# A change to a kernel

A Trainium2 kernel in raw Bass. Each change is traced through the code before it is run; then its result is given, and at the end why.

## The inputs

From the reference program:

~~~python
D_MODEL = 1024
BATCH = 1
SEQ = 512
DEPTH = 2
CHUNK = 64
Q_BLOCK = 128
N_MIXERS = 2
SB_HEADS = 16
SB_HEAD_DIM = D_MODEL // SB_HEADS
DIFF_HEADS = 8
DIFF_HEAD_DIM = D_MODEL // (2 * DIFF_HEADS)
DIFF_V_DIM = 2 * DIFF_HEAD_DIM
ROPE_THETA = 500000.0
ROT_DIM = DIFF_HEAD_DIM // 4
D_FF = -(-8 * D_MODEL // (3 * 256)) * 256
EPS = 1e-6
NEG_INF = -1e30
N_SB = (DEPTH + 1) // 2
N_DIFF = DEPTH // 2
DEPTH_2 = 1
NORM_EPS = 1e-6
POOL_WINDOWS = (2, 4, 8, 16)
POOL_GROUPS = 4
POOL_WIDTH = D_MODEL // 2
POOL_GROUP_DIM = POOL_WIDTH // POOL_GROUPS
ATTN_HEADS = 8
ATTN_HEAD_DIM = 64
ATTN_WIDTH = ATTN_HEADS * ATTN_HEAD_DIM
SSD_HEAD_DIM = 64
SSD_WIDTH = D_MODEL
SSD_HEADS = SSD_WIDTH // SSD_HEAD_DIM
SSD_GROUPS = 2
SSD_STATE = 128
SSD_CONV = 4
SSD_CHUNK = 128
SSD_CONV_CH = SSD_WIDTH + 2 * SSD_GROUPS * SSD_STATE
N_BRANCH = 3
FFN_DIM = 2816
FFN_CONV = 3
IN_TOTAL = sum(IN_SPLITS)
_drawn_inputs = setup_inputs
def setup_inputs(seed=0):
    out = dict(first_inputs(seed))
    for name, value in second_inputs(seed + 1).items():
        if name != "x":
            out[name + "_2"] = value
    return out
def setup_inputs(seed=0):
    import zlib
    import numpy as np
    out = dict(_drawn_inputs(seed))
    spreads = {}
    factors = {'q_norm': 4.804,
     'k_norm': 4.826,
     'lambda_k1': 175.104,
     'lambda_q2': 6.997,
     'lambda_k2': 8.0,
     'sub_norm': 4.884,
     'norm_mix_2': 4.574,
     'ssd_conv_b_2': 6.147,
     'ssd_norm_2': 23.5,
     'norm_ffn_2': 6.045,
     'ffn_conv_b_2': 6.19,
     'norm_final_2': 25.535,
     'lambda_q1': 64.0,
     'ssd_d_2': 64.0,
     'pool_scale_2': 2.715}
    for name, (base, spread) in spreads.items():
        noise = np.random.default_rng([zlib.crc32(name.encode()), seed]).standard_normal(out[name].shape)
        drawn = base * np.exp(spread * noise) if base else spread * noise
        out[name] = jnp.asarray(drawn.astype(out[name].dtype))
    for name, factor in factors.items():
        out[name] = (out[name] * factor).astype(out[name].dtype)
    return out
~~~

## The kernel

This version passes the check below. Parts that the changes do not touch are left out, as marked.

~~~python
import numpy as np
import concourse.bass as bass
from concourse import mybir
from contextlib import ExitStack
P = 128
SEQ = 512
DM = 1024
KT = DM // P
DFF = 2816
FT = DFF // P
NB = SEQ // P
HIDE = -float(2 ** 100)
# ... lines 13 to 17 left out
CREDIT = 2
TABLES = ["ident", "ones", "ones64"]
EXACT = ["neg_from", "neg_before", "keep_ssd", "pick"]
MASKS = ["ident", "hide_sb", "hide_diff", "hide_causal"]
# ... lines 22 to 25 left out
T_SIGN = T_HALF_PI + 1
T_EXACT = T_SIGN + 1
# ... lines 28 to 62 left out
R_ANORM, R_FNORM, R_MNORM, R_FNORM2, R_FINAL = 0, 16, 32, 40, 48
R_PSCALE, R_SCW, R_SCB, R_SNORM = 56, 60, 108, 120
R_FCW, R_FCB, R_QN, R_KN, R_SUB = 128, 260, 304, 305, 306
R_ALL = 307
class At:
    def __init__(self, first, reg=None, step=0):
        self.first, self.reg, self.step = first, reg, step
    def __add__(self, k):
        return At(self.first + k, self.reg, self.step)
    def of(self, times, plus=0):
        k = times * self.first + plus
        return k if self.reg is None else self.reg * (times * self.step) + k
    @property
    def slot(self):
        return self.first % 2
    def half(self):
        return At(self.first // 2, self.reg, self.step // 2)
    def ds(self, size=1):
        return bass.ds(self.of(size), size)
    def ds_from(self, first):
        return bass.ds(self.of(1, first), 1)
    def scale(self, m):
        return At(self.first * m, self.reg, self.step * m)
class Steps:
    def __init__(self, eng, sem, start):
        self.eng, self.sem, self.start, self.n = eng, sem, start, 0
# ... lines 89 to 103 left out
def three_blocks(nc, tables, x, positions, attn_norm, w_in, w_out, q_norm, k_norm, lambda_q1, lambda_k1,
# ... lines 105 to 116 left out
    R_INIT, R_WO, R_DN = 0, [8, 24, 40], [16, 32, 48]
    G_AFTER_WO, G_AFTER_DN = [R_FNORM, R_FNORM + 8, R_FNORM2], [R_ANORM + 8, R_MNORM, R_FINAL]
    ctx = ExitStack()
    with ctx:
        def sem(name):
            return ctx.enter_context(nc.semaphore(name))
# ... lines 123 to 127 left out
        xT = fixed("xT", [P, KT, SEQ])
        h_hi_at = top[0]
        h_hi = fixed("h_hi", [P, KT, SEQ], f32r)
        h_lo = fixed("h_lo", [P, KT, SEQ], f32r)
# ... lines 132 to 134 left out
        tab = fixed("tab", [P, T_EXACT])
        exact = fixed("exact", [P, len(EXACT) * P], f32r)
        masks = fixed("masks", [P, len(MASKS) * P], bf16)
        vec = fixed("vec", [P, R_ALL + 1])
        rsB = fixed("rsB", [P, SEQ])
        sq = fixed("sq", [P, SEQ])
        sq_sum = fixed("sq_sum", [P, SEQ])
# ... lines 142 to 148 left out
        def place(at):
            at = [arena0 + at]
            def new(name, shape, dt=f32):
                t = nc.alloc_sbuf_tensor_at(name, shape, dt, offset=at[0])
                at[0] += 4 * int(np.prod(shape[1:])) + 31 & ~31
                assert at[0] <= nc.sbuf_usable_end, (name, at[0], nc.sbuf_usable_end)
                return t
            return new
        new = place(0)
        x_tok = new("x_tok", [P, NB, DM])
# ... lines 159 to 165 stand in the diff
        qb = [new(f"qb{s}", [P, SEQ]) for s in range(2)]
        kb = [new(f"kb{s}", [P, SEQ]) for s in range(2)]
        vf = new("vf", [P, SEQ])
# ... lines 169 to 172 left out
        soft_t = new("soft_t", [P, 2, sum(SPAN)])
        soft = new("soft", [P, 2, sum(SPAN)])
        soft_hi = new("soft_hi", [P, 2, sum(SPAN)], f32r)
        soft_lo = new("soft_lo", [P, 2, sum(SPAN)], f32r)
        wgt = new("wgt", [P, 2, sum(SPAN)])
        new = place(mix0)
# ... lines 179 to 187 left out
        new = place(0)
# ... lines 189 to 191 left out
        new = place(48 * 1024)
        y_raw = new("y_raw", [P, KT, SEQ])
        new = place(64 * 1024)
        pad = [new(f"pad{s}", [P, 16 + SEQ]) for s in range(3)]
        pdev, pout = new("pdev", [P, SEQ]), new("pout", [P, SEQ])
        new = place(64 * 1024)
# ... lines 198 to 203 left out
        new = place(32 * 1024)
        fprobT = new("fprobT", [P, 2, NB, SEQ])
        new = place(64 * 1024)
# ... lines 207 to 217 left out
        new = place(32 * 1024)
# ... lines 219 to 222 left out
        new = place(91 * 1024)
        fd_z, fd_l = new("fd_z", [48, SEQ]), new("fd_l", [48, SEQ])
        fd_0, fd_c = new("fd_0", [48, SEQ]), new("fd_c", [48, SEQ])
        new = place(103 * 1024)
        grs = [new(f"grs{g}", [P, SEQ]) for g in range(2)]
        new = place(107 * 1024)
        c_fox, c_ssd = new("c_fox", [P, SEQ], f32r), new("c_ssd", [P, SEQ], f32r)
        new = place(109 * 1024)
        w7_hi = [new(f"w7_hi{f}", [P, P], f32r) for f in range(2)]
        w7_lo = [new(f"w7_lo{f}", [P, P], f32r) for f in range(2)]
        new = place(111 * 1024)
        dtT = new("dtT", [P, 2, NB, 16])
        cT = new("cT", [P, NB, 16])
        new = place(64 * 1024)
# ... lines 237 to 239 left out
        new = place(107 * 1024)
        g_sig.append(new("g_sig1", [P, SEQ]))
        m_sum = new("m_sum", [P, SEQ])
        new = place(88 * 1024)
        out_tok = new("out_tok", [P, NB, DM])
        new = place(105 * 1024)
        rs_tok = new("rs_tok", [P, NB])
        new = place(96 * 1024)
        cpad = [new(f"cpad{s}", [P, 2 + SEQ]) for s in range(2)]
        cout = [new(f"cout{s}", [P, SEQ]) for s in range(2)]
        new = place(0)
# ... lines 251 to 257 left out
        S2 = [ctx.enter_context(nc.psum_tensor(f"S{s}", [P, 2, SEQ], f32)) for s in range(2)]
        S = [S2[s // 2][:, s % 2, :] for s in range(4)]
        ob = ctx.enter_context(nc.psum_tensor("ob", [P, SEQ], f32))
        misc = ctx.enter_context(nc.psum_tensor("misc", [P, SEQ], f32))
        second_half = (ob, lin[(V_DN[2] + KT - 2) % 2], lin[(V_DN[2] + KT - 1) % 2], misc)
        def table(name):
            n = TABLES.index(name)
            return tab[:, n * P:(n + 1) * P]
        def table_r(name):
            n = EXACT.index(name)
            return exact[:, n * P:(n + 1) * P]
# ... lines 269 to 278 stand in the diff
        lin_done = sem("lin_done")
        evac = sem("evac")
# ... lines 281 to 287 stand in the diff
        stored = sem("stored")
        sp_turn = sem("sp_turn")
        sb_z, sb_soft_t, sb_soft, sb_exp_in = sem("sb_z"), sem("sb_soft_t"), sem("sb_soft"), sem("sb_exp_in")
# ... lines 291 to 308 left out
        exact_done = sem("exact_done")
        prep, prep_act = sem("prep"), sem("prep_act")
        wo_row, wo_done = sem("wo_row"), sem("wo_done")
        ff_silu, ff_step = sem("ff_silu"), sem("ff_step")
        def out_bank(l, f):
            return {2: (misc, S[0])[l], 3: (S[0], S[1])[l]}.get(f, lin[(V_WO[l] + f) % 2])
# ... lines 315 to 318 left out
        def _(sp):
            N_SETUP = [0]
            def setup(dst, src, to=setup_in):
                sp.dma_start(dst, src).then_inc(to, 16)
                N_SETUP[0] += 1
            def load(u, w, col, kt0=0, kts=KT):
                sp.wait_ge(lo_ready, u.of(1, 1))
                if kts == 4:
# ... lines 327 to 337 stand in the diff
                             (R_FINAL, 8, norm_final_2.rearrange("(k p) -> k p", p=P)),
                             (R_PSCALE, 4, pool_scale_2.rearrange("l (k p) -> (l k) p", p=P)),
                             (R_SCW, 48, ssd_conv_w_2[0].rearrange("j (k p) -> (j k) p", p=P)),
                             (R_SCB, 12, ssd_conv_b_2.rearrange("l (k p) -> (l k) p", p=P)),
                             (R_SNORM, 8, ssd_norm_2.rearrange("l (k p) -> (l k) p", p=P))):
                setup(rows[0][r0:r0 + n, :], v, rows_in)
            fcw = ffn_conv_w_2[0].rearrange("j (k p) -> (j k) p", p=P)
            setup(rows[1][:, :], fcw[0:P, :], rows_in)
            setup(rows[2][0:4, :], fcw[P:P + 4, :], rows_in)
            setup(rows[2][4:48, :], ffn_conv_b_2.rearrange("l (k p) -> (l k) p", p=P), rows_in)
            for half in range(2):
# ... lines 349 to 360 stand in the diff
            setup(cols[32:48, C_A:C_A + 1], ssd_a_log_2[0].rearrange("(h o) -> h o", o=1))
            setup(skip[:, :], ssd_d_2[0].partition_broadcast(P))
            assert N_SETUP[0] == ROWS_IN + SETUPS
            def qkv(layer, pairs, w, u0, cols):
                def one(n, last=None, loaded=0):
                    for j, c in enumerate(cols[loaded:], loaded):
                        load(n.scale(3) + (u0 + j), w, n.of(P, c))
# ... lines 368 to 370 left out
                by_two(sp, pairs, one, 0 if u0 else 2)
            def tiles(n, w, u0):
                def one(f, last=None):
                    load(f + u0, w, f.of(P))
# ... lines 375 to 391 left out
            if until == 3:
# ... lines 393 to 396 left out
                sp.wait_ge(lo_ready, u.of(1, 1))
                for c, x0, n, s_in in ((0, X_F, 8, fd_in), (32, X_DT, 16, raw_in[u.slot])):
                    sp.dma_start(raw[u.slot][:, :, c:c + n], kview(w2)[:, :, x0:x0 + n]).then_inc(s_in, 16)
# ... lines 400 to 413 left out
                for b in range(NB):
                    sp.wait_ge(fin_first, b + 1)
                    sp.wait_ge(fin_second, b + 1)
                    sp.dma_start(out[0, P * b:P * b + P, :], out_tok[:, b, :]).then_inc(stored, 16)
                sp.wait_ge(stored, 64)
                return
            sp.wait_ge(resid, 3 * (R_DN[until - 1] + 8))
            sp.dma_start(out.rearrange("o (k p) t -> p (o k) t", p=P), xT[:, :, :]).then_inc(stored, 16)
            sp.wait_ge(stored, 16)
        @block.scalar
        def _(act):
            act.sem_inc(sq_ready, CREDIT)
            act.sem_inc(sb_w, CREDIT)
            act.sem_inc(df_ors, CREDIT)
            def hi(u):
                act.wait_ge(raw_in[u.slot], u.half().of(16, 16))
                act.wait_ge(lin_done, u.of(1, 1))
                act.activation(w_hi[u.slot][:, :, :], raw[u.slot][:, :, :], ACT.Copy).then_inc(hi_ready, 1)
            def squares(v, r):
                act.wait_ge(evac, v.of(1, 1 + CREDIT))
                act.wait_ge(sq_sums, r.of(1, 2))
                act.activation(sq[:, :], xt[r.slot][:, :], ACT.Square).then_inc(sq_ready, 1)
            def token_scale(n, u=None):
                if u is not None:
                    hi(At(u + 1))
                if n:
                    act.wait_ge(ss_done, n)
                act.activation(rsB[:, :], misc[:, :], ACT.Ln, scale=1.0 / DM, bias=eps_col).then_inc(rs_ready, 1)
                act.wait_ge(rs_ready, 2 * n + 1)
                act.activation(rsB[:, :], rsB[:, :], ACT.Exp, scale=-0.5).then_inc(rs_ready, 1)
            def rotary_and_exps():
# ... lines 445 to 452 left out
                act.activation(lam_sum[:, :], lam_sum[:, :], ACT.Exp).then_inc(prep_act, 1)
                act.activation(cols[32:48, C_A:C_A + 1], cols[32:48, C_A:C_A + 1], ACT.Exp).then_inc(prep_act, 1)
            def stick_breaking(u0):
                def soften(n, g):
# ... lines 457 to 461 left out
                    act.activation(soft_j, soft_j, ACT.Exp, scale=-1.0).then_inc(sb_soft_t, 1)
                    act.wait_ge(sb_soft_t, t.of(3, 2))
                    act.activation(soft_j, soft_j, ACT.Ln, bias=1.0).then_inc(sb_soft_t, 1)
                def weights(n, g):
                    t, j = n.scale(4) + g, NB - 1 - g
                    act.wait_ge(sb_exp_in, t.of(1, 1))
                    act.activation(wgt[:, :, OFF[j]:OFF[j] + SPAN[j]], S2[g % 2][:, :, 0:SPAN[j]], ACT.Exp).then_inc(sb_w, 1)
# ... lines 469 to 493 left out
            def differential(u0, v0):
                def exps(n, i):
                    N = P * (i + 1)
                    act.wait_ge(df_max, n.of(12, 3 * i + 3))
                    for m in range(2):
                        act.activation(prob[i % 2][m][:, 0:N], S[2 * (i % 2) + m][:, 0:N], ACT.Exp,
                                       bias=dmax[:, i % 2, m:m + 1], scale=q_inv[n.slot][:, i, m:m + 1], accum_out=dsum[:, i % 2, m:m + 1]).then_inc(df_p, 1)
# ... lines 501 to 608 left out
            def decays():
                act.wait_ge(fd_step, FD_SUMS)
                for c in range(NB):
                    act.activation(fd_l[32:48, P * c:P * c + P], fd_c[32:48, P * c:P * c + P], ACT.Exp, scale=-1.0,
                                   bias=fd_c[32:48, P * c + P - 1:P * c + P]).then_inc(fd_dec, 1)
            def forgetting():
                def exps(n, i):
                    N, t = P * (i + 1), 4 * n + i
                    act.wait_ge(fx_max, 2 * t + 2)
                    for a in range(2):
                        act.activation(fprob[i % 2][:, a, 0:N], S2[i % 2][:, a, 0:N], ACT.Exp, bias=fmax[:, i, a:a + 1],
                                       accum_out=fsum[:, i, a:a + 1]).then_inc(fx_p, 1)
                def keep(n, i):
# ... lines 622 to 625 left out
                    act.activation(fprobT[:, :, 0:i + 1, P * i:P * i + P],
                                   S2[i % 2][:, :, 0:P * (i + 1)].rearrange("p a (j c) -> p a j c", c=P),
                                   ACT.Copy).then_inc(fx_copied, 1)
# ... lines 629 to 657 left out
            def ssd():
# ... lines 659 to 661 left out
                def silu_z(n):
                    act.wait_ge(evac, V_SSD + 2 * n + 2 + CREDIT)
                    act.activation(zs[n % 2][:, :], z_raw[:, :], ACT.Silu).then_inc(sd_z, 1)
                def group_log(g):
                    act.wait_ge(sd_gs, 4 * g + 4)
                    act.activation(grs[g][:, :], S[3][:, :], ACT.Ln, scale=1.0 / 512, bias=eps_col).then_inc(sd_grs, 1)
                def group_root(g):
                    act.wait_ge(sd_grs, 2 * g + 1)
                    act.activation(grs[g][:, :], grs[g][:, :], ACT.Exp, scale=-0.5).then_inc(sd_grs, 1)
# ... lines 671 to 674 left out
                for n in range(KT):
                    hi(At(U_SSD + 2 * n + 3))
                    for a in range(2):
                        act.wait_ge(sd_dec, 2 * n + a + 1)
                        act.activation(E[a][:, :], S[a][:, :], ACT.Exp).then_inc(sd_E, 1)
                    for a in range(2):
                        for c in range(NB):
                            k = slice(P * c, P * c + P)
                            act.activation(L[a][:, k], S[a][:, k], ACT.Relu, scale=-1.0,
                                           bias=cT[:, c, 2 * n + a:2 * n + a + 1]).then_inc(sd_gap, 1)
                        act.wait_ge(sd_gap, NB * (2 * n + a + 1))
                        act.activation(L[a][:, :], L[a][:, :], ACT.Exp, scale=-1.0).then_inc(sd_L, 1)
# ... lines 687 to 693 left out
                    else:
                        act.wait_ge(evac, V_MRG + 1 + CREDIT)
# ... lines 696 to 699 left out
                    act.activation(y_sq[:, :], y_raw[:, n, :], ACT.Square).then_inc(sd_sq, 1)
# ... lines 701 to 704 left out
            def merge():
                def one(f, last, first=False):
                    for b in range(3):
# ... lines 708 to 712 left out
                        act.wait_ge(evac, f.of(6, V_MRG + 2 * b + 1 + CREDIT))
                        act.activation(g_sig[b % 2][:, :], g_raw[b % 2][:, :], ACT.Sigmoid).then_inc(mg_sig, 1)
                        if first and b == 1:
                            for n in range(4, KT):
                                act.wait_ge(sd_post, POST_SCALED[n])
                                act.activation(ys_hi[:, n, :], y_raw[:, n, :], ACT.Copy).then_inc(sd_hi, 1)
# ... lines 719 to 721 left out
            def conv_swiglu(u0):
# ... lines 723 to 725 left out
                    hi(f.scale(2) + (u0 + 2))
                    act.wait_ge(cv_step, f.of(6, FFCV + 3))
                    act.activation(gate_s[:, :], cout[0][:, :], ACT.Silu).then_inc(ff_silu, 1)
# ... lines 729 to 750 stand in the diff
                else:
                    differential(U_QKV[l], V_QKV[l])
                residual_begun(U_WO[l], V_WO[l], R_WO[l])
                token_scale(2 * l + 1, U_FF[l])
# ... lines 755 to 758 left out
                token_scale(2 * l + 2, None if end else (U_QKV[1], U_POOL)[l])
            if until == 3:
# ... lines 761 to 775 left out
                act.activation(rs_tok[:, :], misc[:, 0:16 * NB:16], ACT.Ln, scale=1.0 / DM, bias=eps_col).then_inc(rs_ready, 1)
                act.wait_ge(rs_ready, 13)
                act.activation(rs_tok[:, :], rs_tok[:, :], ACT.Exp, scale=-0.5).then_inc(rs_ready, 1)
                act.wait_ge(rs_ready, 14)
                for b in range(NB):
                    act.wait_ge(fin_tr, b + 1)
                    act.activation(out_tok[:, b, 0:SEQ], S[b][:, :], ACT.Copy, scale=rs_tok[:, b:b + 1]).then_inc(fin_first, 1)
        @block.vector
        def _(dve):
            dve.sem_inc(evac, CREDIT)
            dve.sem_inc(lo_ready, CREDIT)
# ... lines 787 to 801 left out
            def residual_tile(v, u, f, r, gain, last):
                dve.wait_ge(sq_ready, r.of(1, 1))
# ... lines 804 to 806 left out
            def residual_sum(acc, f, r):
                dve.tensor_tensor(xt[r.slot][:, :], acc[:, :], xT[:, f.ds(), :], ALU.add).then_inc(evac, 1)
            def residual_rest(v, f, r, gain, last):
# ... lines 810 to 818 left out
                if not last:
                    dve.wait_ge(sq_ready, r.of(1, 1 + CREDIT))
                    dve.wait_ge(sq_sums, r.of(1, 2))
                    dve.tensor_tensor(sq_sum[:, :], sq_sum[:, :], sq[:, :], ALU.add).then_inc(sq_sums, 1)
            def residual(v0, u0, r0, gain, per=1):
                if r0 > KT:
                    dve.wait_ge(ss_done, r0 // KT - 1)
                dve.memset(sq_sum[:, :], 0.0).then_inc(sq_sums, 1)
# ... lines 827 to 837 left out
            def residual_begun(l, gain):
# ... lines 839 to 841 left out
                dve.memset(sq_sum[:, :], 0.0).then_inc(sq_sums, 1)
                def take(f):
# ... lines 844 to 847 left out
                    dve.tensor_tensor(xT[:, f, :], out_bank(l, f)[:, :], xT[:, f, :], ALU.add).then_inc(evac, 1)
                def rest(f):
# ... lines 850 to 852 left out
                    dve.tensor_scalar(h_hi[:, f, :], xT[:, f, :], g, None, ALU.mult).then_inc(resid, 2)
                    dve.wait_ge(resid, 3 * r + 2)
                    dve.scalar_tensor_tensor(h_lo[:, f, :], xT[:, f, :], g, h_hi[:, f, :].bitcast(f32), ALU.mult,
                                             ALU.subtract).then_inc(resid, 1)
                    if f < KT - 1:
                        dve.wait_ge(sq_ready, r + 1 + CREDIT)
                        dve.wait_ge(sq_sums, r + 2)
                        dve.tensor_tensor(sq_sum[:, :], sq_sum[:, :], sq[:, :], ALU.add).then_inc(sq_sums, 1)
# ... lines 861 to 877 left out
            def stick_breaking(u0, v0):
                def qkv_tile(n, j):
                    v = n.scale(3) + (v0 + j)
                    leave(v, n.scale(3) + (u0 + j))
                    dst = (qb[n.slot], kb[n.slot], vf)[j]
                    dve.scalar_tensor_tensor(dst[:, :], lin[v.slot][:, :], 0.125 if j == 0 else 1.0, rsB[:, :],
                                             ALU.mult, ALU.mult).then_inc(evac, 1)
# ... lines 885 to 909 left out
                def pair(n, last):
# ... lines 911 to 919 left out
                    if not last:
                        qkv_tile(n + 1, 0)
                        split(u + 2)
                        qkv_tile(n + 1, 1)
                    softplus(n, 3)
                    split(u + 3)
                    if not last:
                        softplus(n + 1, 0)
                        qkv_tile(n + 1, 2)
                    output(n)
                    if not last:
                        values(n + 1)
                split(At(u0))
                split(At(u0 + 1))
# ... lines 934 to 943 stand in the diff
                split(At(u0 + 3))
                finish_preparing()
                by_two(dve, KT, pair)
            def differential(u0, v0):
                def maxima(n, i):
                    s = Steps(dve, df_max, n.scale(12) + 3 * i)
                    dve.wait_ge(df_z, n.of(4, i + 1))
                    for m in range(2):
                        s.did(dve.tensor_reduce(dmax[:, i % 2, m:m + 1], S[2 * (i % 2) + m][:, 0:P * (i + 1)], AX.X, ALU.max))
# ... lines 953 to 969 left out
                def qkv_tile(n, j):
                    v = n.scale(3) + (v0 + j)
                    leave(v, n.scale(3) + (u0 + j))
                    dst = (q_raw[0], q_raw[1], vf)[j]
                    dve.tensor_tensor(dst[:, :], lin[v.slot][:, :], rsB[:, :], ALU.mult).then_inc(evac, 1)
# ... lines 975 to 1048 left out
            def swiglu(layer, u0, v0):
                def one(f, last):
# ... lines 1051 to 1053 left out
                    dve.tensor_tensor(gate[:, :], lin[v.slot][:, :], rsB[:, :], ALU.mult).then_inc(evac, 1)
                    split(u + 2)
                    leave(v + 1, u + 1)
                    dve.tensor_tensor(up[:, :], lin[(v + 1).slot][:, :], rsB[:, :], ALU.mult).then_inc(evac, 1)
# ... lines 1058 to 1314 left out
            def merge():
                def begin():
# ... lines 1317 to 1331 left out
                    def gate_of(b):
                        v = v0 + 2 * b
                        leave(v, u0 + 2 * b)
                        dve.tensor_tensor(g_raw[b % 2][:, :], lin[v.slot][:, :], rsB[:, :], ALU.mult).then_inc(evac, 1)
# ... lines 1336 to 1363 left out
                def one(f, last):
                    s = Steps(dve, mg_step, f.scale(4) + 1)
                    v0, u0 = f.scale(6) + V_MRG, f.scale(6) + U_MRG
                    for b in range(3):
                        v = v0 + 2 * b
                        leave(v, u0 + 2 * b)
                        dve.tensor_tensor(g_raw[b % 2][:, :], lin[v.slot][:, :], rsB[:, :], ALU.mult).then_inc(evac, 1)
# ... lines 1371 to 1388 left out
            def conv_swiglu(u0, v0):
# ... lines 1390 to 1392 left out
                def one(f, last):
                    for j in range(2):
# ... lines 1395 to 1397 left out
                        dve.tensor_tensor(cpad[j][:, 2:], lin[v.slot][:, :], rsB[:, :], ALU.mult).then_inc(evac, 1)
# ... lines 1399 to 1414 left out
            def last_residual():
                dve.wait_ge(ss_done, R_DN[2] // KT - 1)
                dve.memset(sq_sum[:, :], 0.0).then_inc(sq_sums, 1)
                for f in range(KT):
# ... lines 1419 to 1422 left out
                    dve.wait_ge(sq_ready, r.of(1, 1))
                    leave(v, u)
                    dve.tensor_tensor(xt[r.slot][:, :], lin[v.slot][:, :], xT[:, f, :], ALU.add).then_inc(evac, 1)
# ... lines 1426 to 1428 left out
                    if f < KT - 1:
                        dve.wait_ge(sq_ready, r.of(1, 1 + CREDIT))
                        dve.wait_ge(sq_sums, r.of(1, 2))
                        dve.tensor_tensor(sq_sum[:, :], sq_sum[:, :], sq[:, :], ALU.add).then_inc(sq_sums, 1)
                        split(u + 2)
            def final():
                dve.wait_ge(rs_ready, 14)
                for b in range(NB):
                    dve.wait_ge(fin_tr, NB + b + 1)
                    dve.tensor_scalar(out_tok[:, b, SEQ:DM], second_half[b][:, :], rs_tok[:, b:b + 1], None, ALU.mult)\
                       .then_inc(fin_second, 1)
            prep_steps = Steps(dve, prep, At(0))
# ... lines 1441 to 1448 stand in the diff
                s.settle()
                s.did(dve.tensor_scalar(whole[:, :], turn[:, :], float(1 / (2 * np.pi)), ROUND, ALU.mult, ALU.add))
# ... lines 1451 to 1458 left out
                pairs_ = lam_in[:, :, :].rearrange("p (m t) d -> p m t d", t=2)
                s.did(dve.tensor_tensor(lam_prod[:, :, :], pairs_[:, :, 0, :], pairs_[:, :, 1, :], ALU.mult))
# ... lines 1461 to 1466 stand in the diff
                for c, r0, k in ((C_QG, R_QN, 0.125), (C_KG, R_KN, 1.0), (C_SUB, R_SUB, 1.0 - LAM_INIT)):
                    s.did(dve.tensor_scalar(cols[:, c:c + 1], vec[:, r0:r0 + 1], k, None, ALU.mult))
# ... lines 1469 to 1474 left out
                s.did(dve.tensor_scalar(cols[:, C_QS:C_KS + 1], cols[:, C_QS:C_KS + 1], tab[:, T_SIGN:T_SIGN + 1], None, ALU.mult))
                dve.wait_ge(prep_act, 5)
                s.did(dve.tensor_scalar(cols[32:48, C_A:C_A + 1], cols[32:48, C_A:C_A + 1], -1.0, None, ALU.mult))
                dve.wait_ge(prep_act, 4)
                s.did(dve.tensor_tensor(cols[:, C_NLAM:C_NLAM + 1], lam_sum[:, 1:2], lam_sum[:, 0:1], ALU.subtract))
# ... lines 1480 to 1501 stand in the diff
                (stick_breaking, differential)[l](U_QKV[l], V_QKV[l])
                residual_begun(l, G_AFTER_WO[l])
                dve.wait_ge(rs_ready, 4 * l + 4)
                swiglu(l, U_FF[l], V_FF[l])
                residual(V_DN[l], U_DN[l] + 2, R_DN[l], G_AFTER_DN[l], 3)
            if until == 3:
                dve.wait_ge(rs_ready, 10)
# ... lines 1509 to 1515 left out
                dve.wait_ge(rs_ready, 12)
# ... lines 1517 to 1520 left out
        def _(pe):
            pe.sem_inc(lin_done, CREDIT)
            pe.sem_inc(df_pv, 1)
            def product(u, v, hi, lo, k0=0, kts=KT, first=True, last=True, parts=(0, 1, 2), ks=None, late=None, free=None):
                acc, wh, wl = lin[v.slot][:, :], w_hi[u.slot], w_lo[u.slot]
                ks = range(kts) if ks is None else ks
                for part in parts:
                    if part == 0:
                        pe.wait_ge(hi_ready, u.of(1, 1))
                        if first:
                            pe.wait_ge(evac, v.of(1, 1) if free is None else free)
                    if part == 2:
                        pe.wait_ge(lo_ready, u.of(1, 1 + CREDIT))
                    for k in ks:
                        if late and part < 2 and k == kts - 1:
                            pe.wait_ge(late[0], late[1 + part])
                        ins = pe.matmul(acc, (wh, wh, wl)[part][:, k, :], (hi, lo, hi)[part][:, k0 + k, :],
                                        start=first and part == 0 and k == 0, stop=last and part == 2 and k == kts - 1)
                if 2 in parts and ks[-1] == kts - 1:
                    ins.then_inc(lin_done, 1)
            def sum_squares(r0):
                pe.wait_ge(sq_sums, r0 + KT + 1)
                pe.matmul(misc[:, :], table("ones"), sq_sum[:, :], start=True, stop=False)
                pe.wait_ge(sq_ready, r0 + KT + CREDIT)
                pe.matmul(misc[:, :], table("ones"), sq[:, :], start=False, stop=True).then_inc(ss_done, 1)
            def begin_out(l, f, parts, rows=range(KT - 1)):
                u, acc = At(U_WO[l] + f), out_bank(l, f)
                wh, wl = w_hi[u.slot], w_lo[u.slot]
                for part in parts:
# ... lines 1550 to 1553 left out
                    if part == 2:
                        pe.wait_ge(lo_ready, u.of(1, 1 + CREDIT))
# ... lines 1556 to 1560 left out
            def end_out(l, late):
                k = KT - 1
                sem_o, o_hi_there, o_lo_there = late
# ... lines 1564 to 1583 left out
            def stick_breaking(u0, v0, late):
                def scores(n, g):
                    j = NB - 1 - g
                    pe.wait_ge(evac, n.of(3, v0 + 2 + CREDIT))
# ... lines 1588 to 1610 left out
                def weigh(n, g):
# ... lines 1612 to 1615 left out
                    pe.wait_ge(sb_w, (n.scale(4) + g).of(1, 1 + CREDIT))
# ... lines 1617 to 1622 left out
                def turn_values(n):
                    pe.wait_ge(evac, n.of(3, v0 + 3 + CREDIT))
# ... lines 1625 to 1628 left out
                def linear(n, j, parts=(0, 1, 2), late=None):
                    product(n.scale(3) + (u0 + j), n.scale(3) + (v0 + j), h_hi, h_lo, parts=parts, late=late)
                def pair(n, last):
# ... lines 1632 to 1658 left out
                    weigh(n, 3)
                    if last:
                        begin_out(0, 3, (0,))
# ... lines 1662 to 1681 stand in the diff
                linear(At(0), 2, (1, 2))
                scores(At(0), 1)
                turn_values(At(0))
                pe.wait_ge(vec_ready, 2)
                by_two(pe, KT, pair)
            def differential(u0, v0, late):
                def scores(n, i):
# ... lines 1689 to 1691 left out
                    for m in range(2):
                        rows_, dst = slice(64 * m, 64 * m + 64), S[2 * (i % 2) + m]
# ... lines 1694 to 1707 left out
                def qk_sum(n, j, ahead=True):
# ... lines 1709 to 1711 left out
                    if j == 0:
                        pe.matmul(ob[:, :], table("ones64"), q_sq[:, :], start=True, stop=True).then_inc(df_sum, 1)
# ... lines 1714 to 1731 left out
                def out_sum(n):
                    pe.wait_ge(df_osq, n.of(1, 1))
                    pe.wait_ge(df_p, n.of(8, 8))
                    pe.matmul(S[2][:, :], table("ones"), o_sq[:, :], start=True, stop=True).then_inc(df_osum, 1)
                def linear(n, j, parts=(0, 1, 2), late=None):
                    product(n.scale(3) + (u0 + j), n.scale(3) + (v0 + j), h_hi, h_lo, parts=parts, late=late)
# ... lines 1738 to 1827 left out
            def forgetting(last_mix):
                def linear(n, j, parts=(0, 1, 2)):
                    product(At(U_FOX + 3 * n + j), At(V_FOX + 3 * n + j), h_hi, h_lo, parts=parts)
# ... lines 1831 to 1881 left out
                for n in range(4):
# ... lines 1883 to 1887 left out
                    pe.wait_ge(evac, V_FOX + 3 * n + 2 + CREDIT)
# ... lines 1889 to 1922 left out
            def group_sum(n):
# ... lines 1924 to 1926 left out
                pe.matmul(S[3][:, :], table("ones"), y_sq[:, :], start=n % 4 == 0, stop=n % 4 == 3).then_inc(sd_gs, 1)
            def ssd():
# ... lines 1929 to 1935 left out
                for n in range(KT):
                    g = n // 4
                    for a in range(2):
                        r, e = slice(64 * a, 64 * a + 64), 2 * n + a
                        pick = table_r("pick")[r, e:e + 1]
                        pe.matmul(S[a][:, :], pick.to_broadcast([64, P]), c_ssd[r, :], start=True, stop=True).then_inc(sd_dec, 1)
# ... lines 1942 to 1989 left out
            def final():
# ... lines 1991 to 1996 left out
                for b in range(NB):
                    turn(b, 0, S[b])
                pe.wait_ge(sq_sums, R_DN[2] + KT + 1)
                pe.wait_ge(sq_ready, R_DN[2] + KT + CREDIT)
                for b in range(NB):
                    for part, first in ((sq_sum, True), (sq, False)):
                        ins = pe.matmul(misc[:, 16 * b:16 * b + 16], part[:, P * b:P * b + P], table("ones")[:, 0:16], start=first,
                                        stop=not first)
                ins.then_inc(ss_done, 1)
                pe.wait_ge(fin_step, KT)
                for b in range(NB):
# ... lines 2008 to 2028 stand in the diff
                for n, m in enumerate((P, P, 51)):
                    pe.transpose(ob[:, n * P:n * P + m], rows[n][0:m, :], table("ident")[0:m, 0:m]).then_inc(vec_tr, 1)
            def h_late(r_end):
                return resid, 3 * r_end - 1, 3 * r_end
            ff_parts = [(0, 8), (8, 8), (16, 6)]
            for l in range(min(until, 2)):
                r = R_DN[l - 1] if l else R_INIT
                if l:
                    pe.wait_ge(resid, 3 * (r + 7))
# ... lines 2038 to 2040 left out
                pe.wait_ge(resid, 3 * (R_WO[l] + 7))
# ... lines 2042 to 2047 left out
            if until == 3:
                pe.wait_ge(resid, 3 * (R_DN[1] + 7))
# ... lines 2050 to 2056 left out
                product(At(U_WO[2]), At(V_WO[2]), m_hi, m_lo, ks=range(KT - 1))
                residual(U_WO[2], V_WO[2], m_hi, m_lo, [(0, KT)], (mg_step, m - 1, m), KT - 1)
                pe.wait_ge(resid, 3 * (R_WO[2] + 7))
                swiglu(U_FF[2], V_FF[2], R_WO[2], h_late(R_WO[2] + 8))
                g = 3 * FT * 3
                pe.wait_ge(ff_step, g - 3)
# ... lines 2063 to 2068 stand in the diff
POST_HI, POST_ALL = 15, 20
FFCV = 4 * 12
PREP_TURN, PREP_LAM = 8, 10
_INS = ["x", "positions", "attn_norm", "w_in", "w_out", "q_norm", "k_norm", "lambda_q1", "lambda_k1", "lambda_q2",
# ... lines 2073 to 2076 left out
def kernel(**inputs):
# ... lines 2078 to 2089 left out
    tables = nc.dram_tensor("in_tables_dram", t.shape, _mybir.dt.from_np(t.dtype), kind="ExternalInput").ap()
    out = nc.dram_tensor("out_0_dram", (1, SEQ, DM), _mybir.dt.float32, kind="ExternalOutput").ap()
    three_blocks(nc, tables, out=out, **args)
    r = _run(nc, [arrays], core_ids=[0])
    return r.results[0]["out_0_dram"]
~~~

## The check

Each version is built for the chip and then run in the instruction-level simulator with its race detector on. The run must end, and the outputs must be finite and agree with the reference within bounds. A version can fail by a data race, a semaphore race, a deadlock, NaN or inf, wrong values, a read of memory that it has not written, or a refusal by the build. The simulator fills memory that was never written with NaN and refuses most reads of bytes that still belong to an earlier tile. The race detector takes semaphore waits and drains, with what follows from them, as order. Queue order serves between TensorE's matmuls and transposes, except in the row-tile case below; on another engine it does not order a compute instruction's write after an earlier compute instruction's read, whatever the distance. It also counts as data races, when nothing orders them, two engines on one PSUM bank and 32-partition quadrant, reads included; two matmuls from different row tiles of one tiling mode into one bank and quadrant; and two Pool instructions in which different Q7 cores both read or both write the same 16 partitions, the cores being counted from each operand's start partition. A wait on an engine's compute instruction covers its earlier compute instructions. Most reads of SBUF or PSUM bytes last written under another tensor's name are refused, padding included.

## Change 1, to the kernel above

~~~diff
--- before.py
+++ after.py
@@ -159,7 +159,10 @@
         rows = [new(f"rows{n}", [P, P]) for n in range(3)]
         pos_i, turn, whole = new("pos_i", [P, SEQ], i32), new("turn", [P, SEQ]), new("whole", [P, SEQ])
         exact_in = new("exact_in", [P, (len(EXACT) + len(MASKS)) * P])
+        x_ss, x_rs_tok = new("x_ss", [P, NB]), new("x_rs_tok", [P, NB])
         lam_in, lam_prod, lam_sum = new("lam_in", [P, 4, 64]), new("lam_prod", [P, 2, 64]), new("lam_sum", [P, 2])
+        new = place(100 * 1024)
+        x_squared = new("x_squared", [P, DM])
         new = place(0)
         o_hi = new("o_hi", [P, KT, SEQ], f32r)
         o_lo = new("o_lo", [P, KT, SEQ], f32r)
@@ -269,10 +272,10 @@
         def mask(name):
             n = MASKS.index(name)
             return masks[:, n * P:(n + 1) * P]
-        tab_in, rows_in = sem("tab_in"), sem("rows_in")
+        ident_in, tab_in, rows_in = sem("ident_in"), sem("tab_in"), sem("rows_in")
         x_in = [sem(f"x_in{c}") for c in range(4)]
         setup_in = sem("setup_in")
-        x_kept = sem("x_kept")
+        x_kept, x_kept_act = sem("x_kept"), sem("x_kept_act")
         x_hi = sem("x_hi")
         raw_in = [sem("raw_in0"), sem("raw_in1")]
         hi_ready, lo_ready = sem("hi_ready"), sem("lo_ready")
@@ -281,7 +284,7 @@
         vec_tr, vec_ready = sem("vec_tr"), sem("vec_ready")
         x_tr = sem("x_tr")
         sq_ready, sq_sums = sem("sq_ready"), sem("sq_sums")
-        x_sq = sem("x_sq")
+        x_rs, x_spread = sem("x_rs"), sem("x_spread")
         ss_done = sem("ss_done")
         rs_ready = sem("rs_ready")
         resid = sem("resid")
@@ -327,11 +330,15 @@
                     sp.sem_inc(sp_turn, 1)
                 sp.dma_start(raw[u.slot][:, 0:kts, :], kview(w)[:, kt0:kt0 + kts, bass.ds(col, P)])\
                   .then_inc(raw_in[u.slot], 16)
-            sp.dma_start(tab[:, :], tables[:, 0:T_EXACT]).then_inc(tab_in, 16)
-            sp.dma_start(rows[0][R_ANORM:R_ANORM + 16, :], attn_norm.rearrange("l (k p) -> (l k) p", p=P)).then_inc(tab_in, 16)
             for c, x_c in enumerate(x_in):
                 k = slice(2 * P * c, 2 * P * c + 2 * P)
                 sp.dma_start(x_tok[:, :, k], x[0].rearrange("(b p) d -> p b d", p=P)[:, :, k]).then_inc(x_c, 16)
+            load(At(0), w_in[0], 0)
+            load(At(1), w_in[0], DM)
+            setup(pos_i[:, :], positions[0, :].partition_broadcast(P))
+            setup(exact_in[:, :], tables[:, T_EXACT:])
+            for n, v in enumerate((lambda_q1, lambda_k1, lambda_q2, lambda_k2)):
+                setup(lam_in[:, n, :], v[0, :].partition_broadcast(P))
             for r0, n, v in ((R_FNORM, 16, ffn_norm.rearrange("l (k p) -> (l k) p", p=P)),
                              (R_MNORM, 8, norm_mix_2.rearrange("l (k p) -> (l k) p", p=P)),
                              (R_FNORM2, 8, norm_ffn_2.rearrange("l (k p) -> (l k) p", p=P)),
@@ -349,12 +356,6 @@
                 setup(rows[2][48:49, 64 * half:64 * half + 64], q_norm, rows_in)
                 setup(rows[2][49:50, 64 * half:64 * half + 64], k_norm, rows_in)
             setup(rows[2][50:51, :], sub_norm, rows_in)
-            load(At(0), w_in[0], 0)
-            load(At(1), w_in[0], DM)
-            setup(exact_in[:, :], tables[:, T_EXACT:])
-            setup(pos_i[:, :], positions[0, :].partition_broadcast(P))
-            for n, v in enumerate((lambda_q1, lambda_k1, lambda_q2, lambda_k2)):
-                setup(lam_in[:, n, :], v[0, :].partition_broadcast(P))
             setup(pmix[:, :, :], pool_mix_2[0].rearrange("g c d -> c g d"))
             setup(cols[0:8, C_FDB:C_FDB + 1], f_bias_2[0].rearrange("(h o) -> h o", o=1))
             setup(cols[32:48, C_FDB:C_FDB + 1], ssd_dt_bias_2[0].rearrange("(h o) -> h o", o=1))
@@ -729,22 +730,29 @@
                 one(At(0), False, True)
                 one(At(1), False)
                 by_two(act, FT, one, 2)
+            act.dma_start(tab[:, 0:P], tables[:, 0:P]).then_inc(ident_in, 16)
+            act.dma_start(rows[0][R_ANORM:R_ANORM + 16, :], attn_norm.rearrange("l (k p) -> (l k) p", p=P)).then_inc(ident_in, 16)
+            act.dma_start(tab[:, P:], tables[:, P:T_EXACT]).then_inc(tab_in, 16)
             act.preload_act_table_set("natural_log_exp_and_others")
-            act.wait_ge(tab_in, 32)
             eps_col = tab[:, T_EPS:T_EPS + 1]
+            act.wait_ge(vec_ready, 1)
             for f in range(KT):
-                act.wait_ge(x_kept, f + 1)
-                if f >= 2:
-                    act.wait_ge(x_sq, f - 1)
-                act.activation((sq, sq_sum)[f % 2][:, :], xT[:, f, :], ACT.Square).then_inc(sq_ready, 1)
-                if f == 0:
-                    act.wait_ge(vec_ready, 1)
-                act.activation(h_hi[:, f, :], xT[:, f, :], ACT.Copy, scale=vec[:, R_ANORM + f:R_ANORM + f + 1]).then_inc(x_hi, 1)
-                if f == 3:
+                act.wait_ge(x_tr, f + 1)
+                act.activation(h_hi[:, f, :], S[f % 4][:, :], ACT.Copy, scale=vec[:, R_ANORM + f:R_ANORM + f + 1]).then_inc(x_hi, 1)
+                if f in X_ACT:
+                    act.activation(xT[:, f, :], S[f % 4][:, :], ACT.Copy).then_inc(x_kept_act, 1)
+                if f == 5:
                     hi(At(0))
             hi(At(1))
-            act.wait_ge(x_sq, KT)
-            token_scale(0)
+            for b in range(NB):
+                act.activation(x_squared[:, :], x_tok[:, b, :], ACT.Square, accum_out=x_ss[:, b:b + 1]).then_inc(sq_ready, 2)
+                act.wait_ge(sq_ready, CREDIT + 2 * b + 2)
+            act.wait_ge(tab_in, 16)
+            act.activation(x_rs_tok[:, :], x_ss[:, :], ACT.Ln, scale=1.0 / DM, bias=eps_col).then_inc(x_rs, 1)
+            act.wait_ge(x_rs, 1)
+            act.activation(x_rs_tok[:, :], x_rs_tok[:, :], ACT.Exp, scale=-0.5).then_inc(x_rs, 1)
+            act.wait_ge(x_spread, 1)
+            act.activation(rsB[:, :], misc[:, :], ACT.Copy).then_inc(rs_ready, 2)
             for l in range(min(until, 2)):
                 if l == 0:
                     stick_breaking(U_QKV[l])
@@ -934,10 +942,11 @@
                 prepare()
                 dve.wait_ge(rs_ready, 2)
                 qkv_tile(At(0), 0)
+                prepare_masks()
+                qkv_tile(At(0), 1)
                 split(At(u0 + 2))
                 dve.wait_ge(vec_tr, 4)
                 dve.tensor_copy(vec[:, 16:R_ALL], ob[:, 16:R_ALL]).then_inc(vec_ready, 1)
-                qkv_tile(At(0), 1)
                 softplus(At(0), 0)
                 qkv_tile(At(0), 2)
                 values(At(0))
@@ -1441,8 +1450,6 @@
             def prepare():
                 s = prep_steps
                 dve.wait_ge(setup_in, 16 * SETUPS)
-                dve.tensor_copy(masks[:, :], exact_in[:, len(EXACT) * P:]).then_inc(exact_done, 1)
-                dve.tensor_copy(exact[:, :], exact_in[:, 0:len(EXACT) * P]).then_inc(exact_done, 1)
                 s.did(dve.tensor_copy(turn[:, :], pos_i[:, :]))
                 s.settle()
                 s.did(dve.tensor_scalar(turn[:, :], turn[:, :], tab[:, T_FREQ:T_FREQ + 1], None, ALU.mult))
@@ -1461,6 +1468,9 @@
                 s.settle()
                 s.did(dve.tensor_reduce(lam_sum[:, :], lam_prod[:, :, :], AX.X, ALU.add))
                 assert s.n == PREP_LAM
+            def prepare_masks():
+                dve.tensor_copy(masks[:, :], exact_in[:, len(EXACT) * P:]).then_inc(exact_done, 1)
+                dve.tensor_copy(exact[:, :], exact_in[:, 0:len(EXACT) * P]).then_inc(exact_done, 1)
             def finish_preparing():
                 dve.wait_ge(vec_ready, 2)
                 s = prep_steps
@@ -1480,22 +1490,17 @@
                 s.settle()
                 s.did(dve.tensor_scalar(cols[:, C_NLAM:C_NLAM + 1], cols[:, C_NLAM:C_NLAM + 1], LAM_INIT, None, ALU.subtract))
                 s.settle()
-            def h_lo_tile(f):
-                if f == 0:
-                    dve.wait_ge(vec_ready, 1)
+            dve.wait_ge(vec_tr, 1)
+            dve.tensor_copy(vec[:, 0:16], ob[:, 0:16]).then_inc(vec_ready, 1)
+            dve.wait_ge(vec_ready, 1)
+            for f in range(KT):
                 dve.wait_ge(x_hi, f + 1)
-                dve.wait_ge(x_kept, f + 1)
-                dve.scalar_tensor_tensor(h_lo[:, f, :], xT[:, f, :], vec[:, R_ANORM + f:R_ANORM + f + 1],
+                if f in X_ACT:
+                    dve.wait_ge(x_kept_act, X_ACT.index(f) + 1)
+                else:
+                    dve.tensor_copy(xT[:, f, :], S[f % 4][:, :]).then_inc(x_kept, 1)
+                dve.scalar_tensor_tensor(h_lo[:, f, :], S[f % 4][:, :], vec[:, R_ANORM + f:R_ANORM + f + 1],
                                          h_hi[:, f, :].bitcast(f32), ALU.mult, ALU.subtract).then_inc(resid, 3)
-            for f in range(KT):
-                dve.wait_ge(x_tr, f + 1)
-                dve.tensor_copy(xT[:, f, :], S[f % 4][:, :]).then_inc(x_kept, 1)
-                if f == 0:
-                    dve.wait_ge(vec_tr, 1)
-                    dve.tensor_copy(vec[:, 0:16], ob[:, 0:16]).then_inc(vec_ready, 1)
-                else:
-                    h_lo_tile(f - 1)
-            h_lo_tile(KT - 1)
             for l in range(min(until, 2)):
                 if l:
                     dve.wait_ge(rs_ready, 4 * l + 2)
@@ -1662,20 +1667,27 @@
                     if not last:
                         scores(n + 1, 1)
                         turn_values(n + 1)
-                def first_rows(ks):
-                    for k in ks:
-                        pe.wait_ge(x_hi, k + 1)
-                        product(At(u0), At(v0), h_hi, h_lo, parts=(0,), ks=[k])
-                first_rows(range(KT - 2))
-                x_squares(KT - 2)
-                first_rows([KT - 2])
-                x_squares(KT - 1)
-                first_rows([KT - 1])
-                pe.wait_ge(resid, 3 * (R_INIT + 7))
-                linear(At(0), 0, (1, 2), late=late)
+                def first_row(k):
+                    pe.wait_ge(x_hi, k + 1)
+                    product(At(u0), At(v0), h_hi, h_lo, parts=(0,), ks=[k])
+                def first_row_lo(k):
+                    pe.wait_ge(resid, 3 * (R_INIT + k + 1))
+                    product(At(u0), At(v0), h_hi, h_lo, parts=(1,), ks=[k])
+                for k in range(KT):
+                    first_row(k)
+                for k in range(KT - 1):
+                    first_row_lo(k)
                 linear(At(0), 1, (0,))
+                first_row_lo(KT - 1)
+                linear(At(0), 0, (2,))
+                linear(At(0), 1, (1,))
+                pe.wait_ge(x_rs, 2)
+                for b in range(NB):
+                    ins = pe.matmul(misc[:, P * b:P * b + P], x_rs_tok[:, b:b + 1].to_broadcast([P, P]), table("ident"), start=True,
+                                    stop=True)
+                ins.then_inc(x_spread, 1)
                 turn_vectors()
-                linear(At(0), 1, (1, 2))
+                linear(At(0), 1, (2,))
                 linear(At(0), 2, (0,))
                 pe.wait_ge(exact_done, 2)
                 scores(At(0), 0)
@@ -2008,21 +2020,17 @@
                     if b == 3:
                         pe.wait_ge(rs_ready, 13)
                     turn(b, 1, second_half[b])
-            def x_squares(f):
-                pe.wait_ge(sq_ready, f + 1 + CREDIT)
-                pe.matmul(misc[:, :], table("ones"), (sq, sq_sum)[f % 2][:, :], start=f == 0, stop=f == KT - 1).then_inc(x_sq, 1)
-            pe.wait_ge(tab_in, 32)
+            pe.wait_ge(ident_in, 32)
             pe.transpose(ob[:, 0:16], rows[0][0:16, :], table("ident")[0:16, 0:16]).then_inc(vec_tr, 1)
             for f in range(KT):
                 if f % 2 == 0:
                     pe.wait_ge(x_in[f // 2], 16)
                 if f >= 4:
-                    pe.wait_ge(x_kept, f - 3)
+                    pe.wait_ge(resid, 3 * (R_INIT + f - 3))
+                    pe.wait_ge(x_kept, f - 3 - sum(k < f - 3 for k in X_ACT))
                 for b in range(NB):
                     ins = pe.transpose(S[f % 4][:, b * P:(b + 1) * P], x_tok[:, b, f * P:(f + 1) * P], table("ident"))
                 ins.then_inc(x_tr, 1)
-                if f > 1:
-                    x_squares(f - 2)
             def turn_vectors():
                 pe.wait_ge(rows_in, 16 * ROWS_IN)
                 pe.wait_ge(vec_ready, 1)
@@ -2063,6 +2071,7 @@
                 residual(U_DN[2], V_DN[2], gu_hi, gu_lo, ff_parts, (ff_step, g - 1, g))
                 final()
 ROWS_IN, SETUPS = 16, 11
+X_ACT = (1, 3, 5)
 FD_FOX, FD_SUMS, FD_ALL = 11, 17, 22
 SB_SOFT = (0, 3, 7, 11, 15)
 POST_SCALED = {4: 9, 5: 10, 6: 11, 7: 12}
~~~

### Trace

1. The diff, hunk by hunk:
- The arena gains `x_ss` and `x_rs_tok` at `place(0)`, and `x_squared` [P,1024] at `place(100 * 1024)`.
- Semaphores `ident_in`, `x_kept_act`, `x_rs` and `x_spread` are added, and `x_sq` goes.
- SP no longer loads `tab` or the attention-norm rows. The weight loads and the `pos_i`, `exact_in` and `lam_in` setups move earlier.
- ACT issues three DMAs, on `ident_in` (two) and `tab_in` (one). It writes `h_hi` from S, part of `xT`, and per-token sums of squares, then copies `misc` into `rsB`.
- DVE start of stick breaking: the mask copies move into `prepare_masks()`, after `qkv_tile(At(0), 0)`.
- DVE first loop: the vec copy comes first, then the `xT` copy and `h_lo` from S.
- PE: `first_row`, `first_row_lo`, a spread matmul into `misc`, and new waits on `ident_in`, `resid` and `x_kept`.
- `X_ACT = (1, 3, 5)`.

2. Arena. `x_tok` takes 16384 bytes, `rows` 1536, `pos_i`, `turn` and `whole` 6144, and `exact_in` 4096, so `x_ss` starts at 28160 and `x_rs_tok` at 28192. `lam_in` moves by 64 bytes and the group ends near 29.8 KiB, under `o_lo`. Can an `o_lo` write hit `x_rs_tok` early? PE reads it, increments `x_spread`, ACT then gives `rs_ready` 2, and DVE waits on that before any `qkv_tile`, so the attention output comes later. `x_squared` ends at 104 KiB, below `rs_tok` at 105 KiB, so it stays within the arena; it shares bytes with `out_tok` and `grs`, which are used much later. It is never read. ACT waits on `sq_ready` after each write, and DVE's attention work follows `rs_ready` 2.

3. S banks. Do ACT and DVE read one bank together? For f=0, ACT reads S[0] and gives `x_hi` 1; DVE waits for 1, then reads twice. For f=1, ACT reads S[1] twice, giving `x_hi` 2 and `x_kept_act` 1; DVE waits for both. For f=5, S[1] again, `x_kept_act` 3. ACT has by then moved to another bank. Refill by PE: f=4 needs `resid` 3 and `x_kept` 1; f=5 needs 6 and 2-1=1; f=6 needs 9 and 3-1=2; f=7 needs 12 and 4-2=2. Each `resid` follows DVE's waits on ACT, so ACT's reads are covered as well. The PSUM collision rule in the Trainium skill's PSUM page, reads included, is respected here.

4. First loop for deadlock. PE transposes need `ident_in` 32: two DMAs of 16, the full total. ACT waits on `vec_ready` 1, which DVE gives after `vec_tr` 1, PE's first act. ACT reaches f=5, runs `hi(At(0))` (`lin_done` 1 met by the credit of 2, raw load free by credit), then f=6, 7 and `hi(At(1))`. PE finishes the transposes before needing `hi_ready`. The cycle does not form.

5. Counts. `sq_ready` was credit 2 plus eight; now it is 2 plus 4×2 = 10, with waits 4, 6, 8, 10. `rs_ready` was 2 after the first norm and is 2 again, in one increment. `resid` stays at 24. Later thresholds keep their meaning.

6. PE products. `first_row(0)` starts lin[0]; `start` is set only at part 0, k 0. Interleaving `linear(At(0), 1, (0,))` opens the other lin tensor. `linear(At(0), 0, (2,))` closes with one `lin_done`. `first_row_lo(k)` waits for `resid` 3(k+1), so `h_lo[k]` exists. All 24 products of tile 0 occur.

7. Spread. lhsT is `x_rs_tok` column b broadcast to [128,128], rhs the identity, so out[m,n] = `x_rs_tok[n,b]`, columns 128b to 128b+127, four blocks filling `misc`. Each starts afresh and none accumulates later, so the cleared bits do no harm. The broadcast operand has the form of `pick.to_broadcast`. ACT reads `misc` after `x_spread`.

8. ACT reads `x_tok` after `x_tr` 8, and PE waited for every `x_in` before that. Ln reads `x_ss` after `sq_ready` 10, and its bias after `tab_in` 16. The in-place Exp waits for `x_rs` 1.

9. The split of `tab`. Before, one `tab_in` covered the whole table, and PE waited for 32 before its first transpose, so DVE inherited the order through `x_tr`. Now PE waits only on `ident_in`, which covers `tab[:, 0:P]` and the rows. The columns `tab[:, P:]`, which hold everything past the identity, complete on `tab_in`. The printed waits on it shrink to one, ACT's `act.wait_ge(tab_in, 16)` after the four squares.

10. Who reads those columns on DVE? `prepare()` does: `dve.tensor_scalar(turn[:, :], turn[:, :], tab[:, T_FREQ:T_FREQ + 1], ...)`. `TABLES` takes 384 columns, so the scalar columns lie past P. Is DVE ordered after `tab_in` by then? Its waits are `vec_tr` 1 (PE after `ident_in`), `vec_ready` 1 (DVE's own copy), `x_hi` up to 8 and `x_kept_act` up to 3 (both ACT before its `tab_in` wait), whatever the two `split` calls wait on (`split` is left out; `hi(At(0))` and `hi(At(1))` also precede that wait), and `setup_in` 16·11, which SP's own DMAs raise.

11. Does a later wait reach back? `dve.wait_ge(rs_ready, 2)`, which does follow ACT's `tab_in`, stands after `prepare()`. Does the ACT queue order the third DMA before `ident_in`? The Trainium skill's DMA page says completion is not FIFO per issuing engine, and `ident_in` belongs to earlier DMAs anyway. `s.settle()` only waits on DVE's own steps. The DMA write of `tab[:, P:]` and this DVE read therefore have no order.

12. Mask copies. PE waits for `exact_done` 2 before `scores(At(0), 0)`; DVE now gives it after `rs_ready` 2, which PE's spread precedes. `softplus` comes after the copies, so this move is sound.

13. Weighing. In time the small table load probably lands long before `prepare()`, so values would be right, but the race detector goes by order, and the missing edge is there on every schedule. Banks, counts and space hold. The forecast is a data race on `tab` between ACT's DMA and DVE's `T_FREQ` read; only a wait hidden in the left-out lines of `split` would change it.

Verdict before the run: it fails with a data race (chance of passing: 10 in 100).

### Result

The version failed with a data race.

~~~text
RaceCondition: Single-core race (core 0)
READ(tab_58) without proper synchronization with prior op WRITE(tab_58) that updates tab_in to 16, but this READ only waited on tab_in >= 0. The prior op is SDMA packets on HWDGE queue of Activation (qActDynamicHW) engines 0,1,2,3,4,5,6,7,8,9,10,11,12,13,14,15 (#2 on engine 0).
Prior Instruction I-1043 : ACT DMACopy out=[dt.float32@tab_58_set+128:[[452, 128], [1, 324]]] in=[dt.float32@in_tables_dram_set+128:[[1476, 128], [1, 324]]] queue=qActDynamicHW mode=Copy oob_is_err=True cce_op=AluOpType.bypass single_packet=False ant_dge_precooked=True  update:S[tab_in]+=16
Current Instruction I-2975 : DVE TensorScalarPtr wait:S[prep]>=1 out=[dt.float32@turn_77_set:[[512, 128], [1, 512]]] in=[dt.float32@turn_77_set:[[512, 128], [1, 512]], dt.float32@tab_58_set+448:[[452, 128], [1, 1]]] op0=AluOpType.mult reverse0=False op1=AluOpType.bypass reverse1=False apply_transpose=False is_tensor_scalar_addr=False is_scalar_tensor_tensor=False is_tensor_tensor_scan=False negate_second_output=False  update:S[prep]++1
~~~

## Trying a fix

Steps 9 to 11 found this: the `DMACopy` I-1043 writes `tab[:, P:]` (324 columns from 128, `tab_in` += 16), and DVE's I-2975 reads `T_FREQ` (column 448) having waited for `tab_in` >= 0. `prepare()` needs its own wait for 16, before that read.

~~~diff
--- before.py
+++ after.py
@@ -1451,4 +1451,5 @@
                 s = prep_steps
                 dve.wait_ge(setup_in, 16 * SETUPS)
+                dve.wait_ge(tab_in, 16)
                 s.did(dve.tensor_copy(turn[:, :], pos_i[:, :]))
                 s.settle()
~~~

One DMA raises `tab_in`, so 16 is its full total and orders the whole column write before every later DVE read of `tab`. ACT issues that DMA before any of its waits, so no cycle forms. The printed PE reads of `ones` follow `x_rs` or later counts, which follow ACT's own wait. No count or space changes. The remaining risk is a second fault hidden behind this stop, likely in arena reuse or left-out lines. Chance of passing: 88 in 100.

The patched version passed the check.

The run confirms that the wait closes the race on `tab` and that the check finds no second fault behind it; the patched version was not run on a chip. It cures the fault: 16 is the full count of the one DMA on `tab_in`. It gives up only the overlap of `prepare()`'s first step, the copy into `turn`, with that load. The T_SIGN read in `finish_preparing()` comes later on DVE, so it needs no wait.

## Why change 1 failed

The deciding rule is in the Trainium skill's DMA page: only the full completion count of a DMA's semaphore shows that its data has landed. Before the change, `pe.wait_ge(tab_in, 32)` stood before PE's first transpose and covered the whole table, so DVE inherited the order.

On a chip the load would likely land early, but nothing guarantees it; a late one would give wrong rotary angles (not run).

The trace in hindsight. The right cause was reached. Steps 9 to 11 decided it: the split of `tab`, the `T_FREQ` read in `prepare()`, and `rs_ready` 2 arriving too late.

Step 2 is false in one number, "ends near 29.8 KiB": the group ends at 28160 + 32 + 32 + 1024 + 512 + 32 = 29792 bytes, which is 29.09 KiB. Its conclusion stands, as the group still ends below 32 KiB, where `o_lo` ends.

Step 10 rested on the left-out body of `split`, as it said; the first result settles that no wait there supplies the order.

To carry over. When one DMA and its semaphore are split so that work can start on a part, list every reader of the remaining bytes on each engine and find a wait that reaches the new semaphore before its first read, since order once inherited through another engine now covers only the first part.
